# A change to a kernel

A Trainium2 kernel in raw Bass. Each change is traced through the code before it is run; then its result is given, and at the end why.

## The inputs

From the reference program:

~~~python
D_MODEL = 1024
BATCH = 1
SEQ = 256
DEPTH = 2
GRID_W = 64
CTX_LEN = 256
N_MIXERS = 2
HEAD_SIZE = 64
N_HEADS = D_MODEL // HEAD_SIZE
DECAY_LORA = 64
ICLR_LORA = 64
VRES_LORA = 32
GATE_LORA = 128
GN_EPS = 64e-5
N_DIR = 2
CHUNK = 128
SG_GROUPS = 16
SG_FFN = 4 * D_MODEL
SG_HALF = SG_FFN // 2
N_EXPERTS = 16
N_EXPERT_GROUPS = 4
TOP_K = 2
EXPERT_FFN = 512
N_MOD = 6
NORM_EPS = 1e-6
LN_EPS = 1e-5
kernel_name = "hybrid_rwkv7_chunksgu_groupmoe_prefix"
~~~

The reference program's inputs, by name, type and shape:

~~~text
x: float32 [1, 256, 1024]
c: float32 [1, 1024]
ctx: float32 [1, 256, 1024]
c_ctx: float32 [1024]
w_mod: float32 [2, 1024, 6144]
b_mod: float32 [2, 6144]
norm1_g: float32 [2, 1024]
norm2_g: float32 [2, 1024]
rw_mu: float32 [1, 6, 1024]
rw_wr: float32 [1, 1024, 1024]
rw_wk: float32 [1, 1024, 1024]
rw_wv: float32 [1, 1024, 1024]
rw_wo: float32 [1, 1024, 1024]
rw_w0: float32 [1, 2, 1024]
rw_w1: float32 [1, 2, 1024, 64]
rw_w2: float32 [1, 2, 64, 1024]
rw_a0: float32 [1, 2, 1024]
rw_a1: float32 [1, 2, 1024, 64]
rw_a2: float32 [1, 2, 64, 1024]
rw_v0: float32 [0, 1024]
rw_v1: float32 [0, 1024, 32]
rw_v2: float32 [0, 32, 1024]
rw_g1: float32 [1, 1024, 128]
rw_g2: float32 [1, 128, 1024]
rw_kk: float32 [1, 1024]
rw_ka: float32 [1, 1024]
rw_rk: float32 [1, 16, 64]
rw_lnx_g: float32 [1, 1024]
rw_lnx_b: float32 [1, 1024]
sg_w_in: float32 [1, 1024, 4096]
sg_b_in: float32 [1, 4096]
sg_ln_g: float32 [1, 2048]
sg_ln_b: float32 [1, 2048]
sg_w_s: float32 [1, 16, 128, 128]
sg_b_s: float32 [1, 16, 128]
sg_w_out: float32 [1, 2048, 1024]
w_router: float32 [1024, 16]
router_bias: float32 [16]
ex_w_gate: float32 [2, 16, 1024, 512]
ex_w_up: float32 [2, 16, 1024, 512]
ex_w_down: float32 [2, 16, 512, 1024]
final_g: float32 [1024]
~~~

## The kernel

This version passes the check below. Parts that the changes do not touch are left out, as marked.

~~~python
import concourse.bass as bass
from concourse import mybir
from contextlib import ExitStack
from math import exp
F32 = mybir.dt.float32
ACT = mybir.ActivationFunctionType
ALU = mybir.AluOpType
AX = mybir.AxisListType
P = 128
D = 1024
KT = D // P
T = 256
NT = T // P
HEADS, HS = 16, 64
GRID_W = 64
EXPERTS, FFN = 16, 512
FT = FFN // P
HALF = 2048
VG = HALF // P
SLOTS = 64
PAIRS = EXPERTS // 2
MORE = 4
UNIT = 4096
RING = 6
DECAY = exp(-0.5)
LEVELS = [2, 4, 8, 16, 32, 64]
def bc(ap, dim, shape):
    return ap.unsqueeze(dim).broadcast_to(shape)
def build(nc, A, out):
    ctx = ExitStack()
    with ctx:
        def sem(name):
            return ctx.enter_context(nc.semaphore(name))
        ARENA = 53184
        arena = ctx.enter_context(nc.sbuf_tensor("arena", [P, ARENA], F32))
        psum = ctx.enter_context(nc.psum_tensor("psum", [P, 8 * 512], F32))
        def bank(i):
            return psum[:, 512 * i:512 * i + 512]
        class Place:
            def __init__(self, at):
                self.at = at
            def __call__(self, *dims):
                n = 1
                for x in dims:
                    n *= x
                ap = arena[:, self.at:self.at + n]
                self.at += n
                assert self.at <= ARENA, self.at
                if len(dims) == 2:
                    ap = ap.rearrange("p (a b) -> p a b", b=dims[1])
                elif len(dims) == 3:
                    ap = ap.rearrange("p (a b c) -> p a b c", b=dims[1], c=dims[2])
                return ap
        keep = Place(0)
        ident = keep(P)
        ones = keep(P)
        xT = keep(KT, T)
        cols = keep(3, P)
        modc = keep(2, 48, 2)
        silc = keep(KT, 32)
        modsel = keep(2)
        gs = keep(5, KT)
        epsc = keep(4)
        tie = keep(16)
        before = keep(P)
# ... lines 66 to 70 left out
        KEEP_END = keep.at
        c_cols, ctx_cols = cols[:, 0, 0:8], cols[:, 0, 8:16]
        n1_cols = [cols[:, 0, 16 + 8 * l:24 + 8 * l] for l in range(2)]
        n2_cols = [cols[:, 0, 32 + 8 * l:40 + 8 * l] for l in range(2)]
        w0_cols = [cols[:, 0, 48 + 8 * d:56 + 8 * d] for d in range(2)]
        a0_cols = [cols[:, 0, 64 + 8 * d:72 + 8 * d] for d in range(2)]
        kk_cols, ka_cols, rk_cols = cols[:, 0, 80:88], cols[:, 0, 88:96], cols[:, 0, 96:104]
        fin_cols, bu_cols = cols[:, 0, 104:112], cols[:, 0, 112:128]
        bm_cols = [cols[:, 1, 48 * l:48 * l + 48] for l in range(2)]
        mu_cols = [cols[:, 2, 8 * j:8 * j + 8] for j in range(6)]
        RING_AT = KEEP_END
        ring = [arena[:, RING_AT + UNIT * s:RING_AT + UNIT * (s + 1)] for s in range(RING)]
        rw = Place(KEEP_END)
        kT = rw(KT, 2 * T)
        kkT = rw(KT, 2 * T)
        hones = rw(P)
# ... lines 87 to 90 left out
        V = rw(4, D)
# ... lines 92 to 95 left out
        omka = rw(KT)
        rksel = rw(KT, 2)
        smid, send = rw(KT), [rw(KT), rw(KT)]
        lmid, lend = rw(KT), rw(KT)
        bonus = rw(NT, HEADS)
        Yacc = rw(NT, D)
        TEMP_AT = rw.at
        wo = [arena[:, KEEP_END + UNIT * s:KEEP_END + UNIT * (s + 1)] for s in range(2)]
        kk_tmp = [tanw, loa]
        lora1 = arena[:, TEMP_AT - NT * D:TEMP_AT + 1024].rearrange("p (w k c) -> p w k c", w=3, c=P)
        pj = Place(TEMP_AT + 1024)
        xj = [pj(KT, 2 * T)]
        hT = pj(KT, 2 * T)
# ... lines 109 to 111 left out
        xtok = arena[:, pj.at - 3 * UNIT:pj.at - 2 * UNIT].rearrange("p (t d) -> p t d", d=D)
        xcT = xx[:, 0:4, :].rearrange("p a b -> p (a b)").rearrange("p (k t) -> p k t", t=T)
        sq0 = xx[:, 4:8, :].rearrange("p a b -> p (a b)").rearrange("p (k t) -> p k t", t=T)
        crow = arena[0:16, pj.at - UNIT + 384:pj.at - UNIT + 512]
        prow = arena[:, pj.at - UNIT:pj.at - UNIT + 3 * P].rearrange("p (a b) -> p a b", b=P)
# ... lines 117 to 124 left out
        W, U, S = ck(D), ck(D), ck(KT, P)
# ... lines 126 to 157 left out
        rows_in, x_in, small_in, lora1_in, lora2_in = map(sem, ("rows_in", "x_in", "small_in", "lora1_in", "lora2_in"))
        rows_T, cols_ready, sil_ready = sem("rows_transposed"), sem("cols_ready"), sem("silu_ready")
        x_T, xT_ready = sem("x_transposed"), sem("xT_ready")
        loaded = [sem(f"unit_loaded{s}") for s in range(RING)]
        mod_done, mod_row, mod_cols = sem("mod_unit_done"), sem("mod_row_ready"), sem("mod_cols_done")
        c_in, c_T, silc0 = sem("c_in"), sem("c_transposed"), sem("silu_zeros")
        n_sq, n_ss, n_rt, n_m, n_h = map(sem, ("norm_squares", "norm_sum", "norm_root", "norm_scaled", "norm_ready"))
        mods_r, x_tile = sem("mods_ready"), sem("x_tile_updated")
        dst = sem("dve_step")
        xj_ready, pj_mm, pj_ev = sem("mix_ready"), sem("proj_done"), sem("proj_evacuated")
        pslot = [sem("proj_loaded0"), sem("proj_loaded1")]
        kk_raw, kk_sq, kk_ss, kk_mx, kk_rt, kk_ready = map(sem, ("kk_raw", "kk_squares", "kk_sums", "kk_max", "kk_root", "kk_ready"))
        z_mm, z_sig, lmid_r, d0_r, e_r = map(sem, ("z_done", "z_sigmoid", "mid_ready", "log_excl", "exps_ready"))
        til_r, prod_r, bon_mm, bon_ev = map(sem, ("tilde_ready", "bonus_prod", "bonus_done", "bonus_added"))
# ... lines 172 to 186 left out
            def __init__(self, name):
                (self.picked, self.turned, self.given, self.gathered, self.staged, self.gate, self.up, self.silu,
                 self.hidden, self.hidden_turned, self.hidden_ready, self.down, self.out, self.scattered) = (
                    sem(f"{name}_{x}") for x in (
                        "picked", "pick_turned", "gates_turned", "gathered", "staged", "gate_done", "up_done", "silu_done",
                        "hidden_done", "hidden_turned", "hidden_ready", "down_done", "out_ready", "scattered"))
# ... lines 193 to 196 left out
        u_pj, u_gl, v_pj, v_add, v_gl, v_ln0, v_sd, v_ln, ws_tr, ws_ev, sp_mm, sp_ev, go_mm = map(sem, (
            "u_proj", "u_gelu", "v_proj", "v_biased", "v_gelu", "v_var", "v_sd", "v_normed", "ws_transposed", "ws_ready",
            "spatial_done", "spatial_gated", "gmlp_out"))
        f_T, f_ev, stored = sem("out_transposed"), sem("out_ready"), sem("out_stored")
        CONSTS = [0]
        EARLY = 4
        U_MOD0, U_EX0, U_MOD1 = 0, 12, 60
        U_WIN, U_WS, U_MOD1B, U_WOUT, U_EX1 = 64, 72, 73, 81, 85
        U_EX = [U_EX0, U_EX1]
        def mod_at(l, u):
            return U_MOD0 + u if l == 0 else U_MOD1 + u if u < EARLY else U_MOD1B + u - EARLY
        def landings(n):
            elsewhere = sum(1 for at in U_EX if n >= at + RING and (n - at) % RING < 2)
            return 16 * (n // RING + 1 - elsewhere)
        def landed(eng, n):
            eng.wait_ge(loaded[n % RING], landings(n))
        STEPS = [(d, c) for d in range(2) for c in ((0, 1, 2, 3) if d == 0 else (1, 0, 3, 2))]
        def lat_before(n):
            return n // 4 * 2 + max(0, n % 4 - 2)
        def handed_before(n):
            return n // 4 * 3 + n % 4
        def halves(d):
            return [slice(64 * h, 64 * h + 64) for h in ((0, 1), (1, 0))[d]]
        def further(eng, l):
            eng.wait_ge(plan_r, 2 * (l + 1))
            return eng.value_load(plan[0:1, l, 0:1], min_val=0, max_val=MORE)
        block = ctx.enter_context(nc.Block())
        @block.sync
        def _(sp):
            def unit(n, src):
                sp.dma_start(ring[n % RING].rearrange("p (k f) -> p k f", f=src.shape[-1]), src)\
                  .then_inc(loaded[n % RING], 16)
            for i, name in enumerate(("c", "c_ctx")):
                src = A[name].rearrange("a b -> (a b)") if len(A[name].shape) == 2 else A[name]
                sp.dma_start(crow[8 * i:8 * i + 8, :], src.rearrange("(r p) -> r p", p=P)).then_inc(c_in, 16)
            for u in range(12):
                if u == RING:
                    for i, name in enumerate(("ctx", "x")):
                        sp.dma_start(xtok[:, 2 * i:2 * i + 2, :], A[name][0].rearrange("(t p) d -> p t d", p=P)).then_inc(x_in, 16)
                if u >= RING:
                    sp.wait_ge(mod_done, u - RING + 1)
                unit(U_MOD0 + u, A["w_mod"][0].rearrange("(k p) (u f) -> u p k f", p=P, f=512)[u])
            for n, (w, h) in enumerate([(w, h) for w in ("rw_wk", "rw_wv", "rw_wr") for h in range(2)]):
                if n == 1:
                    sp.wait_ge(mod_cols, 12)
                    sp.wait_ge(mods_r, 3)
                if n >= 2:
                    sp.wait_ge(pj_mm, 4 * (n - 1))
                sp.dma_start(slots2[n % 2].rearrange("p (k f) -> p k f", f=512),
                             A[w][0].rearrange("(k p) (h f) -> h p k f", p=P, f=512)[h]).then_inc(pslot[n % 2], 16)
                if n == 1:
                    sp.wait_ge(mod_done, 12)
                    for i, w in enumerate(("rw_w1", "rw_a1")):
                        for d in range(2):
# ... lines 251 to 265 left out
            def experts(l):
# ... lines 267 to 270 left out
                def fetch(j, e, i, done, to=None):
                    s = ring[(U_EX[l] + 2 * j + e) % RING] if to is None else to
                    sp.dma_start(s.rearrange("p (k f) -> p k f", f=src[j].shape[-1]), src[j][i, e]).then_inc(done, 16)
# ... lines 274 to 276 left out
                def second_gate():
                    if l == 1:
                        sp.wait_ge(v_ln, 2)
                        sp.wait_ge(sp_mm, VG)
                    for e in range(2):
                        fetch(0, e, 1, ahead_in, ahead[e])
                for j in ((1, 2, 0), (0, 1, 2))[l]:
# ... lines 284 to 286 left out
                    for e in range(2):
                        n = U_EX[l] + 2 * j + e
                        if l == 1:
                            sp.wait_ge(*freed[n - RING])
                        fetch(j, e, 0, loaded[n % RING])
                    if l == 1 and j == 0:
                        second_gate()
                def stage(j, i):
                    sp.wait_ge(used[j], 1 if j == 0 and i is THIRD else i)
                    for e in range(2):
                        fetch(j, e, i, loaded[(U_EX[l] + 2 * j + e) % RING])
                SECOND, THIRD = 1, 2
# ... lines 299 to 331 left out
            def space(n):
                if n - RING < U_MOD1:
                    sp.wait_ge(freed[n - RING], n_more + PAIRS)
                else:
                    sp.wait_ge(*freed[n - RING])
            def mod_weights(u):
                space(mod_at(1, u))
                unit(mod_at(1, u), A["w_mod"][1].rearrange("(k p) (u f) -> u p k f", p=P, f=512)[u])
# ... lines 340 to 362 left out
        def _(pool):
# ... lines 364 to 366 left out
            def make(ins):
                made[0] += 1
                ins.then_inc(cst, 1)
                pool.wait_ge(cst, made[0])
# ... lines 371 to 383 left out
            CONSTS[0] = made[0]
            pool.wait_ge(mod_done, 12)
            make(pool.memset(hones, 0.0))
            make(pool.memset(merge_mask, 0.0))
# ... lines 388 to 414 left out
        def _(act):
            at = 0
            for name, n in (("c", 8), ("c_ctx", 8), ("norm1_g", 16), ("norm2_g", 16), ("rw_w0", 16), ("rw_a0", 16),
                            ("rw_kk", 8), ("rw_ka", 8), ("rw_rk", 8), ("final_g", 8)):
                src = A[name]
                while len(src.shape) > 1:
                    src = src.rearrange("a b c -> (a b c)") if len(src.shape) == 3 else src.rearrange("a b -> (a b)")
                act.dma_start(prow[at:at + n, 0, :], src.rearrange("(r p) -> r p", p=P)).then_inc(rows_in, 16)
                at += n
            act.dma_start(prow[at:at + 16, 0, :], A["sg_b_in"][0, 0:HALF].rearrange("(r p) -> r p", p=P)).then_inc(rows_in, 16)
            act.dma_start(prow[0:96, 1, :], A["b_mod"].rearrange("l (r p) -> (l r) p", p=P)).then_inc(rows_in, 16)
            act.dma_start(prow[0:48, 2, :], A["rw_mu"][0].rearrange("j (r p) -> (j r) p", p=P)).then_inc(rows_in, 16)
            act.wait_ge(cst, CONSTS[0])
            act.wait_ge(c_T, 1)
            act.wait_ge(silc0, 1)
            act.activation(silc[:, :, 0], bank(4)[:, 0:8], ACT.Silu).then_inc(sil_ready, 1)
            act.activation(silc[:, :, 1], bank(4)[:, 8:16], ACT.Silu).then_inc(sil_ready, 1)
            def mod_rows(l, us):
                rows = (modrow0, modrow1)[l]
                for u in us:
                    act.wait_ge(mod_done, 12 * l + u + 1)
                    if u >= 2:
                        act.wait_ge(mod_cols, 12 * l + u - 1)
                    act.copy(rows[:, u % 2, :], bank(5 + u % 2)).then_inc(mod_row, 1)
            mod_rows(0, range(2))
            act.wait_ge(rows_T, 3)
            for i in range(3):
                n = (P, 96, 48)[i]
                act.copy(cols[:, i, 0:n], bank(0)[:, P * i:P * i + n]).then_inc(cols_ready, 1)
            mod_rows(0, range(2, 8))
            for b in range(8):
                act.wait_ge(x_T, 4 * b + 4)
                dst = xcT if b < 4 else xT
                act.copy(dst[:, 2 * (b % 4):2 * (b % 4) + 2, :], bank(b % 4).rearrange("p (a t) -> p a t", t=T)).then_inc(xT_ready, 1)
            def squares(q, src, sqb):
                for k in range(KT):
                    if q >= 2:
                        act.wait_ge(x_tile, 8 * (q - 2) + k + 1)
                    act.activation(sqb[:, k, :], src[:, k, :], ACT.Square).then_inc(n_sq, 1)
            def root(q, rsb):
                act.wait_ge(n_ss, q + 1)
                act.activation(rsb, bank(0)[:, 0:T], ACT.Sqrt, bias=epsc[:, 0:1], scale=1.0 / D).then_inc(n_rt, 1)
            def norm(q):
                squares(q, xT, sq)
                root(q, rs)
            def shifted(q, shift):
                for k in range(KT):
                    act.wait_ge(n_m, 8 * (q - 2) + k + 1)
                    act.activation(h2T[:, k, :], h2T[:, k, :], ACT.Identity, bias=shift[:, k:k + 1]).then_inc(n_h, 1)
            mod_rows(0, range(8, 9))
            act.wait_ge(xT_ready, 8)
            squares(0, xcT, sq0)
            mod_rows(0, range(9, 10))
            root(0, rs0[0])
            squares(1, xT, sq0)
            mod_rows(0, range(10, 11))
            root(1, rs0[1])
            mod_rows(0, range(11, 12))
            act.wait_ge(mods_r, 3)
            for k in range(KT):
                act.activation(hT[:, k, 0:T], hT[:, k, 0:T], ACT.Identity, bias=modc[:, 0, k:k + 1, 1],
                               scale=gs[:, 0, k:k + 1]).then_inc(n_h, 1)
            def kk_root(m):
                act.wait_ge(kk_mx, m + 1)
                act.activation(kk_tmp[m % 2], kk_tmp[m % 2], ACT.Sqrt).then_inc(kk_rt, 1)
            for q in range(27):
                act.wait_ge(pj_mm, q + 1)
                src = bank(q % 7)
                if q == 24:
# ... lines 484 to 492 left out
                    ins = act.activation(tanw, src, ACT.Tanh)
                elif q == 25:
                    ins = act.copy(loa, src)
                else:
                    ins = act.activation(sigg, src[:, 0:T], ACT.Sigmoid)
                ins.then_inc(pj_ev, 1)
                if 9 <= q < 17:
                    kk_root(q - 9)
            def rates(n, m):
                d = STEPS[n][0]
                act.wait_ge(z_mm, 4 * n + m // 4 + 1)
                act.activation(icl[:, m, :], bank(5 + 2 * (m // 4))[:, P * (m % 4):P * (m % 4) + P], ACT.Sigmoid,
                               bias=a0_cols[d][:, m:m + 1]).then_inc(z_sig, 1)
            def decays(n, m):
                d = STEPS[n][0]
                act.wait_ge(z_mm, 4 * n + 2 + m // 4 + 1)
                if lat_before(n):
                    act.wait_ge(bon_mm, lat_before(n))
                act.activation(sig[:, m, :], bank(1 + 2 * (m // 4))[:, P * (m % 4):P * (m % 4) + P], ACT.Sigmoid,
                               bias=w0_cols[d][:, m:m + 1]).then_inc(z_sig, 1)
            def scales(n):
                act.wait_ge(lmid_r, 2 * n + 2)
                if n:
                    act.wait_ge(s_mid, n)
                act.activation(smid, lmid, ACT.Exp, scale=-DECAY).then_inc(e_r, 1)
                act.activation(send[n % 2], lend, ACT.Exp, scale=-DECAY).then_inc(e_r, 1)
                act.wait_ge(d0_r, n + 1)
                act.activation(E2, D1, ACT.Exp, scale=DECAY).then_inc(e_r, 1)
                act.activation(D0, D0, ACT.Exp, scale=-DECAY).then_inc(e_r, 1)
                act.wait_ge(e_r, 5 * n + 3)
                act.activation(D1, D1, ACT.Exp, scale=-DECAY).then_inc(e_r, 1)
            def y_root(t, count):
                act.wait_ge(var_r, count)
                act.activation(yr[:, HEADS * t:HEADS * t + HEADS], yv[:, HEADS * t:HEADS * t + HEADS], ACT.Sqrt).then_inc(sd_r, 1)
# ... lines 527 to 531 left out
            for n, (d, c) in enumerate(STEPS):
                more, last = n + 1 < len(STEPS), n % 4 == 3
                if not last:
                    for j, dst in enumerate((Btok, Btok, Ktok, Ktok)):
                        act.wait_ge(bk_T, 4 * handed_before(n) + j + 1)
                        act.copy(dst[:, 512 * (j % 2):512 * (j % 2) + 512], bank(4 + j)).then_inc(bk_tok, 1)
                act.wait_ge(w1_mm, 2 * n + 2)
                act.copy(W, psum[:, 0:1024]).then_inc(w1_ev, 1)
                if more:
                    for m in range(8):
                        rates(n + 1, m)
                for i in range(6):
                    for g in range(4):
                        act.wait_ge(tp_mm, 24 * n + 4 * i + g + 1)
                        dst = X if i == 0 else XT
                        act.copy(dst[:, 4 * g:4 * g + 4, :], bank(2 * g).rearrange("p (a b) -> p a b", b=P)).then_inc(tp_ev, 1)
                        if i == 0 and more:
                            decays(n + 1, 2 * g)
# ... lines 550 to 555 left out
                for hf in range(2):
                    act.wait_ge(u_mm, 2 * n + hf + 1)
                    act.copy(U[:, 512 * hf:512 * hf + 512], bank(2 + hf)).then_inc(u_ev, 1)
            act.wait_ge(g_mm, 4)
            act.copy(gT, psum[:, 2048:4096].rearrange("p (k t) -> p k t", t=T)).then_inc(g_ev, 1)
            y_root(0, 2)
            def router(l):
                act.wait_ge(lg_mm, l + 1)
                act.activation(route[:, 0:32], bank(1)[:, 0:32], ACT.Sigmoid).then_inc(sc_r, 1)
                for b in range(4):
                    act.wait_ge(ht_mm, 4 * l + b + 1)
                    act.copy(h2tok[:, b // 2, 512 * (b % 2):512 * (b % 2) + 512], bank(4 + b)).then_inc(ht_r, 1)
            def pair(Q, q):
                act.wait_ge(Q.gathered, q + 1)
                act.copy(xs, psum[:, 2048:3072].rearrange("p (k t) -> p k t", t=P)).then_inc(Q.staged, 1)
                act.wait_ge(Q.gate, q + 1)
                act.activation(sg, bank(4), ACT.Silu).then_inc(Q.silu, 1)
                act.wait_ge(Q.hidden_turned, q + 1)
                act.copy(heT, bank(6).rearrange("p (k t) -> p k t", t=P)).then_inc(Q.hidden_ready, 1)
            def moe(l):
                Q = moe_s[l]
                for b in range(4):
                    act.wait_ge(Q.turned, b + 1)
                    act.copy(giveT[:, 2 * b:2 * b + 2, :], bank(4 + b).rearrange("p (a t) -> p a t", t=T)).then_inc(Q.given, 1)
                with act.Fori(0, PAIRS) as i:
                    pair(Q, i)
                n_more = further(act, l)
                with act.Fori(0, MORE) as i:
                    with act.If(n_more > i):
                        act.wait_ge(Q.turned, i + 5)
                        act.copy(giveT[:, 0, :], bank(4)[:, 0:T]).then_inc(Q.given, 1)
                        pair(Q, i + PAIRS)
            norm(2)
# ... lines 589 to 592 left out
            norm(3)
            act.wait_ge(mods_r, 4)
            shifted(3, modc[:, 1, 0:8, 0])
            for m in range(16):
# ... lines 597 to 603 left out
            for b in range(4):
                act.wait_ge(ws_tr, b + 1)
                act.copy(wsT[:, 4 * b:4 * b + 4, :], bank(b).rearrange("p (a j) -> p a j", j=P)).then_inc(ws_ev, 1)
            act.wait_ge(v_ln0, 2)
            act.activation(rstd, mv[:, :, 1], ACT.Sqrt, bias=epsc[:, 2:3]).then_inc(v_sd, 1)
# ... lines 609 to 614 left out
            for t in range(2):
                act.wait_ge(f_T, 2 * t + 2)
                act.copy(tok_out[:, t, :], psum[:, 1024 + 1024 * t:2048 + 1024 * t]).then_inc(f_ev, 1)
        @block.vector
        def _(dve):
            steps = [0]
            def link(ins):
                steps[0] += 1
                ins.then_inc(dst, 1)
                dve.wait_ge(dst, steps[0])
            def send_step(ins):
                steps[0] += 1
                ins.then_inc(dst, 1)
            def mods(l, tiles, norms, done):
                dve.wait_ge(mod_cols, 12 * l + tiles[1] // 4)
                dve.wait_ge(cols_ready, 3)
                at = slice(*tiles)
                link(dve.tensor_tensor(modc[:, l, at, :], bank(7)[:, 2 * tiles[0]:2 * tiles[1]].rearrange("p (a b) -> p a b", b=2),
                                       bc(bm_cols[l][:, at], 2, [P, tiles[1] - tiles[0], 2]), ALU.add))
                for i, scale, which, g in norms:
                    dve.scalar_tensor_tensor(out=gs[:, i, :], in0=modc[:, l, scale:scale + 8, which], scalar=1.0, in1=g,
                                             op0=ALU.add, op1=ALU.mult).then_inc(mods_r, 1)
                dve.wait_ge(mods_r, done)
            def normed(q, src, dest, rsb):
                dve.wait_ge(n_rt, q + 1)
                link(dve.reciprocal(rsb, rsb))
                link(dve.tensor_tensor(dest, src, bc(rsb, 1, [P, KT, T]), ALU.mult))
            def norm(q, scale):
                dve.wait_ge(n_rt, q + 1)
                link(dve.reciprocal(rs, rs))
                dve.wait_ge(x_tile, 8 * (q - 1))
                for k in range(KT):
                    dve.scalar_tensor_tensor(out=h2T[:, k, :], in0=xT[:, k, :], scalar=scale[:, k:k + 1], in1=rs,
                                             op0=ALU.mult, op1=ALU.mult).then_inc(n_m if q < 5 else n_h, 1)
            dve.memset(silc, 0.0).then_inc(silc0, 1)
            dve.wait_ge(cst, CONSTS[0])
            link(dve.tensor_reduce(modsel, ident.rearrange("p (j w) -> p w j", w=32)[:, 0:2, :], AX.X, ALU.add))
            normed(0, xcT, hT[:, :, 0:T], rs0[0])
            normed(1, xT, hT[:, :, T:2 * T], rs0[1])
            mods(0, (0, 48), ((0, 8, 1, n1_cols[0]), (1, 8, 0, n1_cols[0]), (2, 32, 0, n2_cols[0])), 3)
            for k in range(KT):
                dve.tensor_scalar(hT[:, k, T:2 * T], hT[:, k, T:2 * T], gs[:, 1, k:k + 1], modc[:, 0, k:k + 1, 0],
                                  ALU.mult, ALU.add).then_inc(n_h, 1)
            dve.wait_ge(n_h, 16)
            H, Hh = hT, KT // 2
            for a, b, to, fr, edge in ((0, Hh, slice(1, T), slice(0, T - 1), slice(0, 1)),
# ... lines 661 to 678 left out
            def kk_norms():
                dve.wait_ge(pj_ev, 8)
                dve.wait_ge(cst, CONSTS[1])
                for m in range(KT):
                    dve.tensor_scalar(kkT[:, m, :], kT[:, m, :], kk_cols[:, m:m + 1], None, ALU.mult).then_inc(kk_raw, 1)
                dve.wait_ge(kk_raw, 8)
                def squares(m):
                    dve.tensor_tensor(kk_tmp[m % 2], kkT[:, m, :], kkT[:, m, :], ALU.mult).then_inc(kk_sq, 1)
                squares(0)
                squares(1)
                for m in range(KT):
                    tmp = kk_tmp[m % 2]
                    dve.wait_ge(kk_ss, m + 1)
                    dve.tensor_scalar(tmp, bank(7), 1e-24, None, ALU.max).then_inc(kk_mx, 1)
                    dve.wait_ge(kk_rt, m + 1)
                    link(dve.reciprocal(tmp, tmp))
                    link(dve.tensor_tensor(kkT[:, m, :], kkT[:, m, :], tmp, ALU.mult))
                    if m + 2 < KT:
                        squares(m + 2)
                link(dve.tensor_scalar(omka, ka_cols, -1.0, 1.0, ALU.mult, ALU.add))
                for h in range(2):
                    link(dve.tensor_copy(rksel[64 * h:64 * h + 64, :, h], rk_cols[64 * h:64 * h + 64, :]))
                dve.memset(bonus, 0.0).then_inc(kk_ready, 1)
                dve.wait_ge(kk_ready, 1)
            read_by = (8, 16, 24, 25, 26, 27)
            for i, j in enumerate((2, 3, 0, 1, 4, 5)):
                if i == 3:
                    kk_norms()
                if i >= 2:
                    dve.wait_ge(pj_mm, read_by[i - 2])
                lo = T if j in (0, 5) else 0
                for k in range(KT):
                    dve.scalar_tensor_tensor(out=xj[i % 2][:, k, lo:2 * T], in0=xx[:, k, lo:2 * T],
# ... lines 712 to 735 left out
            def y_bonus(t):
                dve.wait_ge(til_r, 8)
                dve.wait_ge(bon_ev, 4 - t)
                dve.wait_ge(ln_in, 32)
                link(dve.tensor_tensor(yb[t].rearrange("p (h c) -> p h c", c=HS), V[:, 2 + t, :].rearrange("p (h c) -> p h c", c=HS),
                                       bc(bonus[:, t, :], 2, [P, HEADS, HS]), ALU.mult))
                send_step(dve.tensor_tensor(yb[t], yb[t], lnb, ALU.add))
# ... lines 743 to 792 left out
                def masked(dest, b, mask, q):
                    dve.wait_ge(pr_mm, q)
                    dve.tensor_tensor(dest, bank(b).rearrange("p (a t) -> p a t", t=P), bc(mask, 1, [P, 4, P]), ALU.mult).then_inc(pr_ev, 1)
# ... lines 796 to 875 left out
            def residual(src, gate, s, q0, done):
                for m in range(KT):
                    dve.wait_ge(s, q0 + (m // 2 * 2 + 2 if done else 1))
                    dve.scalar_tensor_tensor(out=xT[:, m, :], in0=src(m), scalar=gate[:, m:m + 1], in1=xT[:, m, :],
                                             op0=ALU.mult, op1=ALU.add).then_inc(x_tile, 1)
            halfbank = lambda b0: (lambda m: bank(b0 + m // 2)[:, T * (m % 2):T * (m % 2) + T])
            residual(halfbank(4), modc[:, 0, 16:24, 0], o_mm, 0, True)
            def router(l):
# ... lines 884 to 886 left out
                R = route
# ... lines 888 to 902 left out
                def chosen(val, groups, few, dest):
                    n = groups
                    one = R[:, 128:128 + 16 * n].rearrange("p (g i j) -> p g i j", i=4, j=4)
                    two = R[:, 256:256 + 16 * n].rearrange("p (g i j) -> p g i j", i=4, j=4)
                    vj, vi = bc(val, 2, [P, n, 4, 4]), bc(val, 3, [P, n, 4, 4])
                    send_step(dve.tensor_tensor(one, vj, vi, ALU.is_gt))
                    link(dve.tensor_tensor(two, vj, vi, ALU.is_equal))
                    flat = two.rearrange("p g i j -> p g (i j)")
                    link(dve.tensor_tensor(flat, flat, bc(tie, 1, [P, n, 16]), ALU.mult))
                    link(dve.tensor_tensor(one, one, two, ALU.add))
                    link(dve.tensor_reduce(dest, one, AX.X, ALU.add))
                    link(dve.tensor_scalar(dest, dest, few - 0.5, None, ALU.is_lt))
# ... lines 915 to 930 left out
            def plan_further(l):
                R = route
# ... lines 933 to 965 left out
            def choose(Q):
                rk, wts = route[:, 448:480], route[:, 416:448]
                for t in range(NT):
                    e_s = lambda v: v[:, t, :].rearrange("p (e s) -> p e s", s=SLOTS)
                    dve.tensor_tensor(e_s(pick), bc(rk[:, 16 * t:16 * t + 16], 2, [P, EXPERTS, SLOTS]),
                                      bc(iota[:, 0:SLOTS], 1, [P, EXPERTS, SLOTS]), ALU.is_equal).then_inc(Q.picked, 1)
                    dve.wait_ge(Q.picked, 2 * t + 1)
                    dve.tensor_tensor(e_s(gpick), e_s(pick), bc(wts[:, 16 * t:16 * t + 16], 2, [P, EXPERTS, SLOTS]),
                                      ALU.mult).then_inc(Q.picked, 1)
            def choose_further(Q, i):
                place, gate = [route[:, 480 + 2 * x:482 + 2 * x] for x in range(2)], [route[:, 484 + 2 * x:486 + 2 * x] for x in range(2)]
                done = 4
                def then(ins):
                    nonlocal done
                    done += 1
                    ins.then_inc(Q.picked, 1)
                    dve.wait_ge(Q.picked, i * 11 + done)
                for t in range(NT):
                    A_, B_ = place[0][:, t:t + 1], place[1][:, t:t + 1]
# ... lines 985 to 991 left out
            def pair(Q, q):
                dve.wait_ge(Q.silu, q + 1)
                dve.wait_ge(Q.up, q + 1)
                dve.tensor_tensor(he, sg, bank(5), ALU.mult).then_inc(Q.hidden, 1)
                dve.wait_ge(Q.down, q + 1)
                dve.tensor_copy(ye, psum[:, 3072:4096]).then_inc(Q.out, 1)
            def moe(l):
                Q = moe_s[l]
# ... lines 1000 to 1046 left out
        def _(pe):
            def product(dest, lhs, rhs, k):
                for i in range(k):
                    mm = pe.matmul(dest, lhs(i), rhs(i), start=(i == 0), stop=(i == k - 1))
                return mm
            def mod_unit(l, u):
                n = mod_at(l, u)
                landed(pe, n)
                if u >= 2:
                    pe.wait_ge(mod_row, 12 * l + u - 1)
                for k in range(KT):
                    at = slice(32 * (k % 4), 32 * (k % 4) + 32)
                    mm = pe.matmul(bank(5 + u % 2)[at, :], silc[:, k, :], ring[n % RING][:, 512 * k:512 * k + 512],
                                   start=(k < 4), stop=(k >= 4))
                mm.then_inc(mod_done, 1)
            def mod_turn(l, u):
                pe.wait_ge(mod_row, 12 * l + u + 1)
                for m in range(4):
                    j = 4 * u + m
                    mm = pe.matmul(bank(7)[:, 2 * j:2 * j + 2], (modrow0, modrow1)[l][:, u % 2, P * m:P * m + P], modsel,
                                   start=True, stop=True)
                mm.then_inc(mod_cols, 1)
            pe.wait_ge(cst, CONSTS[0])
            def norm(q, sqb):
                for k in range(KT):
                    pe.wait_ge(n_sq, 8 * q + max(k + 1, 2))
                    mm = pe.matmul(bank(0)[:, 0:T], ones, sqb[:, k, :], start=(k == 0), stop=(k == KT - 1))
                mm.then_inc(n_ss, 1)
            pe.wait_ge(c_in, 32)
            pe.transpose(bank(4)[:, 0:16], crow, ident[0:16, 0:16]).then_inc(c_T, 1)
            pe.wait_ge(sil_ready, 2)
            pe.wait_ge(dst, 1)
            for u in range(12):
                mod_unit(0, u)
                if u:
                    mod_turn(0, u - 1)
                if u == 1:
                    pe.wait_ge(rows_in, 16 * 13)
                    for i in range(3):
                        n = (P, 96, 48)[i]
                        pe.transpose(bank(0)[:, P * i:P * i + n], prow[0:n, i, :], ident[0:n, 0:n]).then_inc(rows_T, 1)
                if u == 9:
                    pe.wait_ge(xT_ready, 8)
                    norm(0, sq0)
                if u == 10:
                    pe.wait_ge(n_rt, 1)
                    norm(1, sq0)
                if u == 7:
                    pe.wait_ge(cols_ready, 3)
                    pe.wait_ge(x_in, 32)
                    for b in range(8):
                        if b >= 4:
                            pe.wait_ge(xT_ready, b - 3)
                        for a in range(2):
                            for t in range(2):
                                k = 2 * (b % 4) + a
                                pe.transpose(bank(b % 4)[:, T * a + P * t:T * a + P * t + P],
                                             xtok[:, 2 * (b // 4) + t, P * k:P * k + P], ident).then_inc(x_T, 1)
            mod_turn(0, 11)
            pe.wait_ge(n_rt, 2)
            def modulation1(us):
                for u in us:
                    mod_unit(1, u)
                    if u > us[0]:
                        mod_turn(1, u - 1)
                mod_turn(1, us[-1])
            def slot(n):
                pe.wait_ge(pslot[n % 2], 16 * (n // 2 + 1))
                return slots2[n % 2].rearrange("p (k f) -> p k f", f=512)
            def kk_sum(m):
                pe.wait_ge(kk_sq, m + 1)
                if m:
                    pe.wait_ge(kk_mx, m)
                pe.matmul(bank(7), hones, kk_tmp[m % 2], start=True, stop=True).then_inc(kk_ss, 1)
            q = 0
            for m in range(8):
                if m % 4 == 0:
                    w = slot(m // 4)
                if q >= 7:
                    pe.wait_ge(pj_ev, q - 6)
                for k in range(KT):
                    if m == 0:
                        pe.wait_ge(xj_ready, k + 1)
                    mm = pe.matmul(bank(q % 7), w[:, k, P * (m % 4):P * (m % 4) + P], xj[0][:, k, :], start=(k == 0), stop=(k == KT - 1))
                mm.then_inc(pj_mm, 1)
                q += 1
            pe.wait_ge(xj_ready, 16)
            for hf in range(2):
                w = slot(2 + hf)
                for t in range(4):
                    pe.wait_ge(pj_ev, q - 6)
                    product(bank(q % 7), lambda k: xj[1][:, k, P * t:P * t + P], lambda k: w[:, k, :], KT).then_inc(pj_mm, 1)
# ... lines 1139 to 1158 left out
            def place(h):
                return 8 * (h // 8) + 4 * (h % 2) + h % 8 // 2
            def rows_of(h):
                return slice(64 * (h % 2), 64 * (h % 2) + 64)
            def low_rank(n):
                d, c = STEPS[n]
                rows = slice(64 * d, 64 * d + 64)
                for i, src in ((1, loa), (0, tanw)):
                    for m in range(8):
                        mm = pe.matmul(bank(4 * i + 1 + 2 * (m // 4))[:, P * (m % 4):P * (m % 4) + P], lora2[rows, i, P * m:P * m + P],
                                       src[rows, P * c:P * c + P], start=True, stop=True)
                        if m % 4 == 3:
                            mm.then_inc(z_mm, 1)
            low_rank(0)
            for n, (d, c) in enumerate(STEPS):
# ... lines 1174 to 1181 left out
                def pairs(left, right, b0):
                    for g in range(4):
                        for a in range(4):
                            h = 8 * (g // 2) + 2 * a + g % 2
                            mm = pe.matmul(bank(b0 + g)[:, P * a:P * a + P], left[rows_of(h), h // 2, :],
                                           right[rows_of(h), h // 2, :], start=True, stop=True)
                        mm.then_inc(pr_mm, 1)
                def by_head(at, m, left, right, with_state, done):
                    if with_state is not None:
                        pe.matmul(psum[:, at + P * m:at + P * m + P], with_state[:, m, :], S[:, m, :], start=True, stop=False,
                                  skip_group_check=True)
                    for h in (2 * m, 2 * m + 1):
                        mm = pe.matmul(psum[:, at + 64 * h:at + 64 * h + 64], left[:, place(h), :], right[:, 64 * h:64 * h + 64],
                                       start=with_state is None, stop=True, skip_group_check=with_state is not None)
                    if m % 4 == 3:
                        mm.then_inc(done, 1)
# ... lines 1198 to 1234 left out
                def turn(src, i, g):
                    for a in range(4):
                        mm = pe.transpose(bank(2 * g)[:, P * a:P * a + P], src[:, 4 * g + a, :], ident)
                    mm.then_inc(tp_mm, 1)
# ... lines 1239 to 1316 left out
            def router(l, q):
# ... lines 1318 to 1330 left out
                M = [route[:, 384 + 16 * t:400 + 16 * t] for t in range(2)]
                R = bank(3)
# ... lines 1333 to 1337 left out
            def turn_gates(Q):
                pe.wait_ge(Q.picked, 4)
                for b in range(4):
                    for a in range(2):
                        for t in range(NT):
                            i = 2 * b + a
                            mm = pe.transpose(bank(4 + b)[:, T * a + P * t:T * a + P * t + P],
                                              gpick[:, t, P * i:P * i + P], ident)
                    mm.then_inc(Q.turned, 1)
            def gather(Q, i, given):
                pe.wait_ge(Q.given, given)
                for k in range(KT):
                    for t in range(NT):
                        mm = pe.matmul(psum[:, 2048 + P * k:2048 + P * k + P], h2tok[:, t, P * k:P * k + P],
                                       pick[:, t, 0:P] if i is None else pick[:, t, bass.ds(i * P, P)], start=(t == 0), stop=(t == NT - 1))
                mm.then_inc(Q.gathered, 1)
            def scatter(Q, q, i, opening=False):
                pe.wait_ge(Q.out, q + 1)
                for m in range(KT):
                    mm = pe.matmul(bank(m // 2)[:, T * (m % 2):T * (m % 2) + T], ye[:, P * m:P * m + P], giveT[:, i, :],
                                   start=(opening and m % 2 == 0), stop=False, skip_group_check=True)
                mm.then_inc(Q.scattered, 1)
            FIRST, SECOND = 0, 1
# ... lines 1361 to 1385 left out
            def moe(l):
                def weights(i):
                    def wait(j):
                        if i is SECOND and j == 0:
                            pe.wait_ge(ahead_in, 32 * (l + 1))
                            return
                        for e in range(2):
                            n = U_EX[l] + 2 * j + e
                            pe.wait_ge(loaded[n % RING], i * 16 + landings(n) - (16 if j == 0 and i is not FIRST else 0))
                    return wait
                Q = moe_s[l]
# ... lines 1397 to 1483 left out
_INS = ["x", "c", "ctx", "c_ctx", "w_mod", "b_mod", "norm1_g", "norm2_g", "rw_mu", "rw_wr", "rw_wk", "rw_wv", "rw_wo",
# ... lines 1485 to 1487 left out
def kernel(**inputs):
# ... lines 1489 to 1493 left out
    for name in _INS:
        a = np.ascontiguousarray(inputs[name])
        arrays[f"in_{name}"] = a
        aps[name] = nc.dram_tensor(f"in_{name}", a.shape, mybir.dt.from_np(a.dtype), kind="ExternalInput").ap()
    out = nc.dram_tensor("out_0", (1, T, D), F32, kind="ExternalOutput").ap()
# ... lines 1499 to 1501 left out
~~~

## The check

Each version is built for the chip and then run in the instruction-level simulator with its race detector on. The run must end, and the outputs must be finite and agree with the reference within bounds. A version can fail by a data race, a semaphore race, a deadlock, NaN or inf, wrong values, a read of memory that it has not written, or a refusal by the build. The simulator fills memory that was never written with NaN and refuses most reads of bytes that still belong to an earlier tile. The race detector takes semaphore waits and drains, with what follows from them, as order. Queue order serves between TensorE's matmuls and transposes, except in the row-tile case below; on another engine it does not order a compute instruction's write after an earlier compute instruction's read, whatever the distance. It also counts as data races, when nothing orders them, two engines on one PSUM bank and 32-partition quadrant, reads included; two matmuls from different row tiles of one tiling mode into one bank and quadrant; and two Pool instructions in which different Q7 cores both read or both write the same 16 partitions, the cores being counted from each operand's start partition. A wait on an engine's compute instruction covers its earlier compute instructions. Most reads of SBUF or PSUM bytes last written under another tensor's name are refused, padding included.

## Change 1, to the kernel above

~~~diff
--- before.py
+++ after.py
@@ -31,7 +31,7 @@
     with ctx:
         def sem(name):
             return ctx.enter_context(nc.semaphore(name))
-        ARENA = 53184
+        ARENA = 53200
         arena = ctx.enter_context(nc.sbuf_tensor("arena", [P, ARENA], F32))
         psum = ctx.enter_context(nc.psum_tensor("psum", [P, 8 * 512], F32))
         def bank(i):
@@ -55,7 +55,7 @@
         ident = keep(P)
         ones = keep(P)
         xT = keep(KT, T)
-        cols = keep(3, P)
+        cols, mus = keep(2, P), keep(48)
         modc = keep(2, 48, 2)
         silc = keep(KT, 32)
         modsel = keep(2)
@@ -77,7 +77,7 @@
         kk_cols, ka_cols, rk_cols = cols[:, 0, 80:88], cols[:, 0, 88:96], cols[:, 0, 96:104]
         fin_cols, bu_cols = cols[:, 0, 104:112], cols[:, 0, 112:128]
         bm_cols = [cols[:, 1, 48 * l:48 * l + 48] for l in range(2)]
-        mu_cols = [cols[:, 2, 8 * j:8 * j + 8] for j in range(6)]
+        mu_cols = [mus[:, 8 * j:8 * j + 8] for j in range(6)]
         RING_AT = KEEP_END
         ring = [arena[:, RING_AT + UNIT * s:RING_AT + UNIT * (s + 1)] for s in range(RING)]
         rw = Place(KEEP_END)
@@ -99,6 +99,7 @@
         lmid, lend = rw(KT), rw(KT)
         bonus = rw(NT, HEADS)
         Yacc = rw(NT, D)
+        rw.at = max(rw.at, RING_AT + RING * UNIT - 1024)
         TEMP_AT = rw.at
         wo = [arena[:, KEEP_END + UNIT * s:KEEP_END + UNIT * (s + 1)] for s in range(2)]
         kk_tmp = [tanw, loa]
@@ -162,6 +163,7 @@
         mod_done, mod_row, mod_cols = sem("mod_unit_done"), sem("mod_row_ready"), sem("mod_cols_done")
         c_in, c_T, silc0 = sem("c_in"), sem("c_transposed"), sem("silu_zeros")
         n_sq, n_ss, n_rt, n_m, n_h = map(sem, ("norm_squares", "norm_sum", "norm_root", "norm_scaled", "norm_ready"))
+        n_div = sem("norm_divided")
         mods_r, x_tile = sem("mods_ready"), sem("x_tile_updated")
         dst = sem("dve_step")
         xj_ready, pj_mm, pj_ev = sem("mix_ready"), sem("proj_done"), sem("proj_evacuated")
@@ -200,6 +202,7 @@
         f_T, f_ev, stored = sem("out_transposed"), sem("out_ready"), sem("out_stored")
         CONSTS = [0]
         EARLY = 4
+        FIRST_MODS = 9
         U_MOD0, U_EX0, U_MOD1 = 0, 12, 60
         U_WIN, U_WS, U_MOD1B, U_WOUT, U_EX1 = 64, 72, 73, 81, 85
         U_EX = [U_EX0, U_EX1]
@@ -229,17 +232,21 @@
             for i, name in enumerate(("c", "c_ctx")):
                 src = A[name].rearrange("a b -> (a b)") if len(A[name].shape) == 2 else A[name]
                 sp.dma_start(crow[8 * i:8 * i + 8, :], src.rearrange("(r p) -> r p", p=P)).then_inc(c_in, 16)
-            for u in range(12):
-                if u == RING:
-                    for i, name in enumerate(("ctx", "x")):
-                        sp.dma_start(xtok[:, 2 * i:2 * i + 2, :], A[name][0].rearrange("(t p) d -> p t d", p=P)).then_inc(x_in, 16)
-                if u >= RING:
-                    sp.wait_ge(mod_done, u - RING + 1)
-                unit(U_MOD0 + u, A["w_mod"][0].rearrange("(k p) (u f) -> u p k f", p=P, f=512)[u])
+            def first_mods(us):
+                for u in us:
+                    if u >= RING:
+                        sp.wait_ge(mod_done, u - RING + 1)
+                    unit(U_MOD0 + u, A["w_mod"][0].rearrange("(k p) (u f) -> u p k f", p=P, f=512)[u])
+            first_mods(range(EARLY))
+            sp.wait_ge(rows_in, 16 * 13)
+            for i, name in enumerate(("ctx", "x")):
+                sp.dma_start(xtok[:, 2 * i:2 * i + 2, :], A[name][0].rearrange("(t p) d -> p t d", p=P)).then_inc(x_in, 16)
+            first_mods(range(EARLY, FIRST_MODS))
             for n, (w, h) in enumerate([(w, h) for w in ("rw_wk", "rw_wv", "rw_wr") for h in range(2)]):
                 if n == 1:
+                    first_mods(range(FIRST_MODS, 12))
                     sp.wait_ge(mod_cols, 12)
-                    sp.wait_ge(mods_r, 3)
+                    sp.wait_ge(n_div, 2)
                 if n >= 2:
                     sp.wait_ge(pj_mm, 4 * (n - 1))
                 sp.dma_start(slots2[n % 2].rearrange("p (k f) -> p k f", f=512),
@@ -436,12 +443,11 @@
                     if u >= 2:
                         act.wait_ge(mod_cols, 12 * l + u - 1)
                     act.copy(rows[:, u % 2, :], bank(5 + u % 2)).then_inc(mod_row, 1)
-            mod_rows(0, range(2))
+            mod_rows(0, range(EARLY))
             act.wait_ge(rows_T, 3)
             for i in range(3):
                 n = (P, 96, 48)[i]
-                act.copy(cols[:, i, 0:n], bank(0)[:, P * i:P * i + n]).then_inc(cols_ready, 1)
-            mod_rows(0, range(2, 8))
+                act.copy(cols[:, i, 0:n] if i < 2 else mus, bank(0)[:, P * i:P * i + n]).then_inc(cols_ready, 1)
             for b in range(8):
                 act.wait_ge(x_T, 4 * b + 4)
                 dst = xcT if b < 4 else xT
@@ -461,19 +467,20 @@
                 for k in range(KT):
                     act.wait_ge(n_m, 8 * (q - 2) + k + 1)
                     act.activation(h2T[:, k, :], h2T[:, k, :], ACT.Identity, bias=shift[:, k:k + 1]).then_inc(n_h, 1)
-            mod_rows(0, range(8, 9))
+            mod_rows(0, range(4, 5))
             act.wait_ge(xT_ready, 8)
             squares(0, xcT, sq0)
-            mod_rows(0, range(9, 10))
             root(0, rs0[0])
+            mod_rows(0, range(5, 6))
             squares(1, xT, sq0)
-            mod_rows(0, range(10, 11))
             root(1, rs0[1])
-            mod_rows(0, range(11, 12))
-            act.wait_ge(mods_r, 3)
+            mod_rows(0, range(6, 7))
+            act.wait_ge(mods_r, 2)
+            act.wait_ge(n_div, 1)
             for k in range(KT):
                 act.activation(hT[:, k, 0:T], hT[:, k, 0:T], ACT.Identity, bias=modc[:, 0, k:k + 1, 1],
                                scale=gs[:, 0, k:k + 1]).then_inc(n_h, 1)
+            mod_rows(0, range(7, FIRST_MODS))
             def kk_root(m):
                 act.wait_ge(kk_mx, m + 1)
                 act.activation(kk_tmp[m % 2], kk_tmp[m % 2], ACT.Sqrt).then_inc(kk_rt, 1)
@@ -496,6 +503,8 @@
                 else:
                     ins = act.activation(sigg, src[:, 0:T], ACT.Sigmoid)
                 ins.then_inc(pj_ev, 1)
+                if 1 <= q < 4:
+                    mod_rows(0, range(q + 8, q + 9))
                 if 9 <= q < 17:
                     kk_root(q - 9)
             def rates(n, m):
@@ -638,7 +647,7 @@
             def normed(q, src, dest, rsb):
                 dve.wait_ge(n_rt, q + 1)
                 link(dve.reciprocal(rsb, rsb))
-                link(dve.tensor_tensor(dest, src, bc(rsb, 1, [P, KT, T]), ALU.mult))
+                dve.tensor_tensor(dest, src, bc(rsb, 1, [P, KT, T]), ALU.mult).then_inc(n_div, 1)
             def norm(q, scale):
                 dve.wait_ge(n_rt, q + 1)
                 link(dve.reciprocal(rs, rs))
@@ -649,9 +658,10 @@
             dve.memset(silc, 0.0).then_inc(silc0, 1)
             dve.wait_ge(cst, CONSTS[0])
             link(dve.tensor_reduce(modsel, ident.rearrange("p (j w) -> p w j", w=32)[:, 0:2, :], AX.X, ALU.add))
+            mods(0, (0, 16), ((0, 8, 1, n1_cols[0]), (1, 8, 0, n1_cols[0])), 2)
             normed(0, xcT, hT[:, :, 0:T], rs0[0])
             normed(1, xT, hT[:, :, T:2 * T], rs0[1])
-            mods(0, (0, 48), ((0, 8, 1, n1_cols[0]), (1, 8, 0, n1_cols[0]), (2, 32, 0, n2_cols[0])), 3)
+            dve.wait_ge(n_div, 2)
             for k in range(KT):
                 dve.tensor_scalar(hT[:, k, T:2 * T], hT[:, k, T:2 * T], gs[:, 1, k:k + 1], modc[:, 0, k:k + 1, 0],
                                   ALU.mult, ALU.add).then_inc(n_h, 1)
@@ -702,6 +712,8 @@
                 dve.wait_ge(kk_ready, 1)
             read_by = (8, 16, 24, 25, 26, 27)
             for i, j in enumerate((2, 3, 0, 1, 4, 5)):
+                if i == 2:
+                    mods(0, (16, 48), ((2, 32, 0, n2_cols[0]),), 3)
                 if i == 3:
                     kk_norms()
                 if i >= 2:
@@ -1076,33 +1088,36 @@
             pe.transpose(bank(4)[:, 0:16], crow, ident[0:16, 0:16]).then_inc(c_T, 1)
             pe.wait_ge(sil_ready, 2)
             pe.wait_ge(dst, 1)
-            for u in range(12):
+            for u in range(EARLY):
                 mod_unit(0, u)
                 if u:
                     mod_turn(0, u - 1)
-                if u == 1:
-                    pe.wait_ge(rows_in, 16 * 13)
-                    for i in range(3):
-                        n = (P, 96, 48)[i]
-                        pe.transpose(bank(0)[:, P * i:P * i + n], prow[0:n, i, :], ident[0:n, 0:n]).then_inc(rows_T, 1)
-                if u == 9:
-                    pe.wait_ge(xT_ready, 8)
-                    norm(0, sq0)
-                if u == 10:
-                    pe.wait_ge(n_rt, 1)
-                    norm(1, sq0)
-                if u == 7:
-                    pe.wait_ge(cols_ready, 3)
-                    pe.wait_ge(x_in, 32)
-                    for b in range(8):
-                        if b >= 4:
-                            pe.wait_ge(xT_ready, b - 3)
-                        for a in range(2):
-                            for t in range(2):
-                                k = 2 * (b % 4) + a
-                                pe.transpose(bank(b % 4)[:, T * a + P * t:T * a + P * t + P],
-                                             xtok[:, 2 * (b // 4) + t, P * k:P * k + P], ident).then_inc(x_T, 1)
-            mod_turn(0, 11)
+            mod_turn(0, EARLY - 1)
+            pe.wait_ge(rows_in, 16 * 13)
+            for i in range(3):
+                n = (P, 96, 48)[i]
+                pe.transpose(bank(0)[:, P * i:P * i + n], prow[0:n, i, :], ident[0:n, 0:n]).then_inc(rows_T, 1)
+            pe.wait_ge(cols_ready, 3)
+            pe.wait_ge(x_in, 32)
+            for b in range(8):
+                if b >= 4:
+                    pe.wait_ge(xT_ready, b - 3)
+                for a in range(2):
+                    for t in range(2):
+                        k = 2 * (b % 4) + a
+                        pe.transpose(bank(b % 4)[:, T * a + P * t:T * a + P * t + P],
+                                     xtok[:, 2 * (b // 4) + t, P * k:P * k + P], ident).then_inc(x_T, 1)
+            mod_unit(0, 4)
+            pe.wait_ge(xT_ready, 8)
+            norm(0, sq0)
+            pe.wait_ge(mods_r, 2)
+            mod_turn(0, 4)
+            mod_unit(0, 5)
+            pe.wait_ge(n_rt, 1)
+            norm(1, sq0)
+            for u in range(6, FIRST_MODS):
+                mod_turn(0, u - 1)
+                mod_unit(0, u)
             pe.wait_ge(n_rt, 2)
             def modulation1(us):
                 for u in us:
@@ -1115,6 +1130,8 @@
                 return slots2[n % 2].rearrange("p (k f) -> p k f", f=512)
             def kk_sum(m):
                 pe.wait_ge(kk_sq, m + 1)
+                if m == 0:
+                    pe.wait_ge(mods_r, 3)
                 if m:
                     pe.wait_ge(kk_mx, m)
                 pe.matmul(bank(7), hones, kk_tmp[m % 2], start=True, stop=True).then_inc(kk_ss, 1)
@@ -1129,6 +1146,10 @@
                         pe.wait_ge(xj_ready, k + 1)
                     mm = pe.matmul(bank(q % 7), w[:, k, P * (m % 4):P * (m % 4) + P], xj[0][:, k, :], start=(k == 0), stop=(k == KT - 1))
                 mm.then_inc(pj_mm, 1)
+                if 1 <= m <= 4:
+                    mod_turn(0, FIRST_MODS - 2 + m)
+                if 1 <= m < 4:
+                    mod_unit(0, FIRST_MODS - 1 + m)
                 q += 1
             pe.wait_ge(xj_ready, 16)
             for hf in range(2):
~~~

### Trace

1. The diff, hunk by hunk.
- `ARENA` goes from 53184 to 53200 floats per partition.
- `cols` shrinks to `keep(2, P)`. The new `mus = keep(48)` holds the third block, and `mu_cols` reads it.
- `rw.at` is raised to at least `RING_AT + RING * UNIT - 1024`, so `TEMP_AT` and everything placed by `pj` may move up.
- New semaphore `n_div`; new constant `FIRST_MODS = 9`.
- SP: mod units 0..3, a wait on `rows_in`, `xtok`, then units 4..8. Projection load n=0 follows. At n=1 come units 9..11, then the waits on `mod_cols` 12 and `n_div` 2.
- ACT: `mod_rows` calls are redistributed. Rows 9, 10, 11 come after evacuations q=1, 2, 3.
- DVE: `normed` increments `n_div` in place of a linked step. `mods` is split into tiles (0,16) early and (16,48) at i=2.
- PE: the prologue is reordered. Turns 8..11 and units 9..11 move into the kT projection loop. `kk_sum(0)` waits on `mods_r` 3.

2. Space: keep saves 384 − (256 + 48) = 80 floats, and the arena gains 16. The `rw.at` floor puts `TEMP_AT + 1024` at or past the ring's end, so `xj[0]`, the first tile of `pj`, starts after ring slot 5. Some of the `Place` calls are left out, so the total cannot be formed. The assert in `Place` would catch an overflow; no overflow follows from the printed lines.

3. Who writes `mus` before it is read? ACT does: `act.copy(cols[:, i, 0:n] if i < 2 else mus, ...)`. At i=2, n=48 and the source is `bank(0)[:, 256:304]`, so the shapes agree at [128, 48]. PE transposed `prow[0:48, 2, :]` there, and ACT waits `rows_T` 3. The increment is the third on `cols_ready`, and `mods` waits for 3 before DVE uses the result. This is closed.

4. Does `sp.wait_ge(rows_in, 16 * 13)` hang? ACT issues ten named row loads, one for `sg_b_in`, one for `b_mod` and one for `rw_mu`, which is 13 at 16 each, or 208. None waits on SP, so the wait is met.

5. Prologue counts on PE, u = 0..3. Unit 2 waits `mod_row` 1 and unit 3 waits `mod_row` 2. Turns 0, 1, 2 follow units 1, 2, 3, and `mod_turn(0, EARLY - 1)` makes `mod_cols` 4. ACT row 2 waits `mod_done` 3 and `mod_cols` 1; row 3 waits `mod_done` 4 and `mod_cols` 2. Both are met.

6. Can DVE's early read of bank 7 collide with PE's turn 4? `mods(0, (0, 16), ...)` waits `mod_cols` 16//4 = 4 and reads bank 7 columns 0..32 in a linked step. Only then does it raise `mods_r` to 2. PE has `pe.wait_ge(mods_r, 2)` before `mod_turn(0, 4)`. The conflict on that bank is excluded.

7. Is `hT` ordered after `normed`? ACT waits `n_div` 1 before touching columns 0:T, and DVE waits `n_div` 2 before its own columns. Both increments come from the one in-order VectorE stream and sit on the producing instructions. The order holds.

8. Middle of the prologue. ACT does row 4, squares and root for q=0, row 5, squares and root for q=1, row 6, `hT`, then rows 7 and 8. PE does unit 4, norm 0, turn 4, unit 5, norm 1, then turn 5/unit 6, turn 6/unit 7, turn 7/unit 8. Turn 7 waits `mod_row` 8, which ACT gives after `hT`; that needs only `mods_r` 2 and `n_div` 1. Row 8 waits `mod_done` 9 and `mod_cols` 7, with turns 0..7 giving 8. PE leaves the prologue with `mod_done` 9 and `mod_cols` 8.

9. Ring slots for units 9, 10, 11 are 3, 4, 5. SP waits `mod_done` 4, 5, 6, all reached in the prologue. These loads are issued after the n=0 load and before the `mod_cols` wait, so PE can get them.

10. The projection loop by hand.
- m=0: `slot(0)` waits `pslot[0]` 16, which the n=0 load gives. Bank 0.
- m=1: bank 1, then `mod_turn(0, 8)` makes `mod_cols` 9 and `mod_unit(0, 9)` uses bank 6.
- m=2: turn 9 waits `mod_row` 10, from ACT after q=1. `mod_cols` becomes 10, and unit 10 uses bank 5.
- m=3: turn 10 makes `mod_cols` 11, and unit 11 uses bank 6.
- m=4: `if m % 4 == 0: w = slot(m // 4)` comes first, and only after the matmuls of m=4 does `mod_turn(0, 11)` come.

11. Can `slot(1)` at m=4 be met? It waits `pslot[1]` ≥ 16 * (1 // 2 + 1) = 16. The first increment of `pslot[1]` is the n=1 load (second half of `rw_wk`). SP stands before that load at `sp.wait_ge(mod_cols, 12)`. The only increments of `mod_cols` are those of `mod_turn`, one per turn, and turns 0..10 give 11. The twelfth is `mod_turn(0, 11)`, with index `FIRST_MODS - 2 + m` = 11 at m=4, behind PE's wait on `pslot[1]`. SP needs PE's turn 11; PE needs SP's n=1 load. The cycle closes with `mod_cols` at 11 and `pslot[1]` at 0.

12. Could anything break the cycle? Each engine meets its own waits in program order, so neither the turn nor the load can pass the wait ahead of it. The later loads on `pslot[1]` (n=3, 5) stand behind n=1 on SP. Before the change all twelve turns preceded the projection, so the wait for 12 could be met. DVE joins the stall at `mods(0, (16, 48), ...)`, which also waits `mod_cols` 12, and ACT stalls at `pj_mm` 5.

13. Is a race met earlier? Banks 5 and 6 are next written at q=5 and q=6, past the stall. `kT` takes ring slot 0, whose last unit, 6, was consumed in the prologue before any `pj_mm`. `hones` is written only after `pool.wait_ge(mod_done, 12)`. The exact places of `slots2`, `modrow0` and `rs0` are left out, so an overlap of the now earlier n=0 load cannot be judged; nothing printed shows one.

14. Weighing: steps 10 to 12 give a circular wait between SP and PE that does not depend on timing or data. The remaining places close or cannot be judged. The forecast is a hang at the start of projection tile m=4, with the run never ending.

Verdict before the run: it deadlocks (chance of passing: 2 in 100).

### Result

The version deadlocked.

~~~text
DeadlockException: Deadlock detected!
simulate(): machine quiescent with 52 timeline(s) still parked — deadlock:
  core 0 I-10922: parked on SemWait { wait: SyncWait { sync_type: semaphore, id: 96, ant_name: Some("barrier_Pool_Activation_PE_DVE_SP_gather"), wait_mode: sem_ge_imm, wait_value: Some(4), wait_reg: None }, receive_overhead_ns: 8 }
  core 0 I-2004: parked on SemWait { wait: SyncWait { sync_type: semaphore, id: 119, ant_name: Some("mod_cols_done"), wait_mode: sem_ge_imm, wait_value: Some(12), wait_reg: None }, receive_overhead_ns: 11 }
  core 0 I-4657: parked on SemWait { wait: SyncWait { sync_type: semaphore, id: 136, ant_name: Some("proj_loaded1"), wait_mode: sem_ge_imm, wait_value: Some(16), wait_reg: None }, receive_overhead_ns: 29 }
[cut]
~~~

## Trying a fix

Step 11 found this fault. The message's `mod_cols_done` at 12 is the count that both SP's wait before load n=1 and DVE's wait in `mods(0, (16, 48), ...)` ask for, and `proj_loaded1` at 16 is PE's `slot(1)` at m=4. Turn 11 must precede `slot(1)`; SP's wait likely protects rows in that slot and stays. The message is cut.

~~~diff
--- before.py
+++ after.py
@@ -1147,8 +1147,9 @@
                     mm = pe.matmul(bank(q % 7), w[:, k, P * (m % 4):P * (m % 4) + P], xj[0][:, k, :], start=(k == 0), stop=(k == KT - 1))
                 mm.then_inc(pj_mm, 1)
-                if 1 <= m <= 4:
+                if 1 <= m < 4:
                     mod_turn(0, FIRST_MODS - 2 + m)
-                if 1 <= m < 4:
                     mod_unit(0, FIRST_MODS - 1 + m)
+                if m == 3:
+                    mod_turn(0, 11)
                 q += 1
             pe.wait_ge(xj_ready, 16)
~~~

At m=3 `pj_mm` is already 4 and unit 11 makes `mod_done` 12, so ACT can give row 11 after q=3 with `mod_cols` at 11. Turn 11 then makes `mod_cols` 12 before `slot(1)`, and SP issues n=1. Banks 5 and 6 are free before q=5 and q=6. The risk is a hidden overlap: `modrow0`, `xx` and `slots2` have left-out addresses, and rows 9 to 11 now live beside the mixing. Chance of passing: 80 in 100.

The patched version passed the check.

The run confirms that turn 11 ahead of `slot(1)` ends the hang, and in the simulator no overlap feared in the forecast showed; it was not run on a chip. The patch cures the fault and keeps the change. It gives up an overlap: PE now waits for row 11 before the products of m=4, not after them. That SP's wait protects rows in that slot is a guess at left-out lines.

## Why change 1 failed

The deciding rule comes from the code: each engine meets its waits in program order, and neither increment has another source. Before the change, all twelve turns stood ahead of the first `slot` call, which kept the two waits apart. A chip would hang too; the Trainium skill's "Debugging Trainium Hangs" names an unsatisfiable set of semaphore waits as a usual cause (not run).

The trace in hindsight. The forecast was right, and by the real cause. Step 11 decided it, and step 10 supplied the order inside trip m=4. Steps 2 and 13 left the space total and the places of `slots2`, `modrow0` and `rs0` open because those lines are left out. The patched version keeps the same layout and the early n=0 load, so the check settles both doubts for the simulator. The trace named no second fault, and the run showed none.

To carry over. When work that raises a semaphore moves later on its engine, take each count that another engine waits for, list every wait that the raising engine now meets before it reaches that count, and ask whether what would meet one of them stands behind the other engine's wait for that count.
